# A change to a kernel

A Trainium2 kernel in raw Bass. Each change is traced through the code before it is run; then its result is given, and at the end why.

## The inputs

From the reference program:

~~~python
D_MODEL = 1024
BATCH = 1
SEQ = 256
DEPTH = 1
CHUNK = 64
Q_BLOCK = 128
TOKEN_BLOCK = 128
EPS = 1e-6
SB_HEADS = 8
SB_HEAD_DIM = 64
SB_WIDTH = SB_HEADS * SB_HEAD_DIM
MLA_HEADS = 8
MLA_NOPE_DIM = 64
MLA_ROPE_DIM = 32
MLA_QK_DIM = MLA_NOPE_DIM + MLA_ROPE_DIM
MLA_V_DIM = 64
MLA_Q_RANK = 384
MLA_KV_RANK = 256
MLA_WIDTH = MLA_HEADS * MLA_V_DIM
ROPE_THETA = 10000.0
MIX_WIDTH = SB_WIDTH + MLA_WIDTH
IN_SPLITS = (SB_WIDTH, 2 * SB_WIDTH, 3 * SB_WIDTH,
             3 * SB_WIDTH + MLA_Q_RANK,
             3 * SB_WIDTH + MLA_Q_RANK + MLA_KV_RANK)
IN_PROJ_WIDTH = 3 * SB_WIDTH + MLA_Q_RANK + MLA_KV_RANK + MLA_ROPE_DIM
PEER_HEADS = 8
PEER_N_KEYS = 128
PEER_N_EXPERTS = PEER_N_KEYS * PEER_N_KEYS
PEER_KEY_DIM = 256
PEER_HALF_DIM = PEER_KEY_DIM // 2
PEER_TOPK = 16
DEPTH_2 = 2
GRID_W = 64
CTX_LEN = 256
FOURIER_WIDTH = D_MODEL // 4
FOURIER_GROUPS = 4
FOURIER_GROUP_DIM = FOURIER_WIDTH // FOURIER_GROUPS
DIFF_WIDTH = D_MODEL - FOURIER_WIDTH
def setup_inputs(seed=0):
    out = dict(first_inputs(seed))
    for name, value in second_inputs(seed + 1).items():
        if name != "x":
            out[name + "_2"] = value
    return out
def setup_inputs(seed=0):
    import zlib
    import numpy as np
    out = dict(_drawn_inputs(seed))
    spreads = {}
    factors = {'cq_norm': 5.559,
     'ckv_norm': 3.715,
     'q_norm': 4.879,
     'k_norm': 4.94,
     'sb_out_norm': 4.996,
     'mla_out_norm': 5.003,
     'ffn_norm': 8.0,
     'peer_w_q': 4.932,
     'peer_sub_keys': 4.917,
     'peer_u': 5.431,
     'peer_v': 4.919,
     'mix_norm_g_2': 2.792,
     'ev_lambda_q2_2': 8.0,
     'ev_lambda_k2_2': 8.0,
     'ev_subln_g_2': 25.98,
     'od_pw1_b_2': 43.292,
     'od_dw_b_2': 34.499,
     'od_ln_g_2': 91.336,
     'od_ln_b_2': 200.0,
     'od_pw2_b_2': 156.907,
     'ada_b_2': 3.474,
     'ffn_norm_g_2': 8.0,
     'ev_lambda_q1_2': 6.025,
     'ev_lambda_k1_2': 3.77}
    for name, (base, spread) in spreads.items():
        noise = np.random.default_rng([zlib.crc32(name.encode()), seed]).standard_normal(out[name].shape)
        drawn = base * np.exp(spread * noise) if base else spread * noise
        out[name] = __import__('jax').numpy.asarray(drawn.astype(out[name].dtype))
    for name, factor in factors.items():
        out[name] = (out[name] * factor).astype(out[name].dtype)
    return out
~~~

## The kernel

This version passes the check below. Parts that the changes do not touch are left out, as marked.

~~~python
from contextlib import ExitStack
import numpy as np
import concourse.bass as bass
from concourse import mybir
ALU = mybir.AluOpType
ACT = mybir.ActivationFunctionType
F32 = mybir.dt.float32
F32R = mybir.dt.float32r
I32 = mybir.dt.int32
U32 = mybir.dt.uint32
AX = mybir.AxisListType
P = 128
T = 256
TB = T // P
D = 1024
KC = D // P
# ... lines 17 to 19 left out
QKD, NOPE, ROPE = 96, 64, 32
ATT = 3 * P
# ... lines 22 to 24 left out
H2, VD = 6, 128
S2 = 2 * T
FF = 2816
# ... lines 28 to 33 stand in the diff
NB = 4
LAMBDA_INIT = 0.2
FF_PEEL, FF_UNROLL, FF_LOOPS = 3, 4, 4
# ... lines 37 to 45 stand in the diff
    t += [("uq", c) for c in range(3)] + [("ukv", c) for c in range(2)]
    t += [("ada", c) for c in range(32, NADA)]
    t += [("wo", c) for c in range(8)]
# ... lines 49 to 52 left out
    t += [("eo", c) for c in range(8)]
    for layer in range(2):
        if layer:
            t += [("pw1", c) for c in range(16)] + [("pw2", c) for c in range(8)]
# ... lines 57 to 88 left out
def plan_groups():
# ... lines 90 to 122 left out
            g.append((what, i))
    g += [("sn", p) for p in range(3)] + [("eo", c) for c in range(4)]
# ... lines 125 to 131 stand in the diff
    g.append(("norm", 12))
    return g
TILES = plan_tiles()
GROUPS = plan_groups()
TILE_NO = {name: n for n, name in enumerate(TILES)}
GROUP_NO = {name: n for n, name in enumerate(GROUPS)}
# ... lines 138 to 170 left out
def build(nc, d):
    with ExitStack() as ctx:
        def sb(name, shape, dt=F32):
            return ctx.enter_context(nc.sbuf_tensor(name, shape, dt))
        def sem(name):
            return ctx.enter_context(nc.semaphore(name))
# ... lines 177 to 181 left out
        x = sb("x", [P, KC, T])
        hh = sb("hh", [P, KC, T], F32R)
        hl = sb("hl", [P, KC, T], F32R)
        sq = sb("sq", [P, 2048])
# ... lines 186 to 190 left out
        prm = sb("prm", [P, pn])
        cst = sb("cst", [P, cn])
        pos_i = sb("pos_i", [P, TB], I32)
        ms = sb("ms", [P, T])
        rms = sb("rms", [P, T])
        rinv = sb("rinv", [P, T])
# ... lines 197 to 203 stand in the diff
        acc = [ctx.enter_context(nc.psum_tensor(f"acc{i}", [P, 512], F32)) for i in range(4)]
        def par(name):
            return prm[:, po[name][0]:po[name][1]]
        def con(name):
            return cst[:, co[name][0]:co[name][1]]
        ident, ones, iota = con("ident"), con("ones"), con("iota")
        ntri, nones, mask = con("ntri"), con("nones"), con("mask")
        def cut(spec, base=0):
            out, at = {}, base
            for name, n in spec:
                out[name] = arena[:, at:at + n]
                at += n
            assert at <= J * T, at
            return out
        a1 = cut([("sbq", 1024), ("sbk", 1024), ("sbv", 1024), ("cq", 768), ("ckv", 512), ("kpe", 64),
# ... lines 219 to 225 stand in the diff
        cq = a1["cq"].rearrange("p (c t) -> p c t", t=T)
        ckv = a1["ckv"].rearrange("p (c t) -> p c t", t=T)
        kpe = a1["kpe"].rearrange("p (b n) -> p b n", b=TB)
        cqn = a1["cqn"].rearrange("p (c t) -> p c t", t=T)
        ckvn = a1["ckvn"].rearrange("p (c t) -> p c t", t=T)
        two = {k: a1[k].rearrange("p (b n) -> p b n", b=2) for k in ("az", "sp", "spm", "dd", "la", "pa", "E", "PT")}
        sbT = a1["sbT"].rearrange("p (c t) -> p c t", t=T)
        mlaT = a1["mlaT"].rearrange("p (c t) -> p c t", t=T)
        mixed = a1["mixed"].rearrange("p (c t) -> p c t", t=T)
        qt = a1["qt"].rearrange("p (b h e) -> p b h e", b=TB, h=H1)
        kt = a1["kt"].rearrange("p (b h e) -> p b h e", b=TB, h=H1)
        vt = a1["vt"].rearrange("p (b h e) -> p b h e", b=TB, h=H1)
        qkT = a1["qkT"].rearrange("p (h n) -> p h n", h=H1)
        tsq = a1["tsq"].rearrange("p (n e) -> p n e", e=QKD)
        rope_t = a1["rope"].rearrange("p (k n) -> p k n", k=6)
# ... lines 241 to 255 left out
        c2o, c2n = offsets(CONSTS2)
# ... lines 257 to 271 left out
        aT = a3["aT"].rearrange("p (s t) -> p s t", s=4)
        oT = a3["oT"].rearrange("p (h t) -> p h t", h=H2)
# ... lines 274 to 284 stand in the diff
        low_by_pool, low_by_dve = sem("low_by_pool"), sem("low_by_dve")
        tile_used = sem("tile_used")
# ... lines 287 to 296 left out
        act_step, dve_step, pool_step = sem("act_step"), sem("dve_step"), sem("pool_step")
# ... lines 298 to 313 left out
        c_silu = sem("c_silu")
        router_max = sem("router_max")
        router_exp = sem("router_exp")
# ... lines 317 to 322 stand in the diff
        neg_max2 = sem("neg_max2")
        diff_probs = sem("diff_probs")
# ... lines 325 to 329 left out
        silued = sem("silued")
        final = sem("final")
# ... lines 332 to 337 stand in the diff
            eng.wait_ge(tile_used, at(it, per, split_no, n + 1))
        def split_high(n, it=None, per=0):
# ... lines 340 to 344 left out
            nc.scalar.activation(wh[:, q % 2, :], ring[:, s, :], ACT.Copy).then_inc(high_ready, 1)
        def split_low(eng, n, it=None, per=0):
# ... lines 347 to 353 left out
        def low_ready(eng, n, it=None, per=0):
# ... lines 355 to 360 left out
        def full(eng, name):
            b = GROUP_NO[name] % NB
            if name in LAST_TILE:
                used(eng, LAST_TILE[name])
            else:
                eng.wait_ge(bank_full[b], bank_fills(name))
            return psr[b]
        def drains(ins, name):
            return ins.then_inc(bank_drained[GROUP_NO[name] % NB], 1)
        def drained(eng, name):
            b, u = use(GROUP_NO[name], NB)
            eng.wait_ge(bank_drained[b], u + 1)
        def sm(b, k):
            return stat[:, b, k:k + 1]
        def pair_done(eng, name, base, hd):
            if hd % 2 == 0:
                eng.wait_ge(half_out, base + hd // 2 + 1)
# ... lines 378 to 397 left out
        def _(sp):
# ... lines 399 to 403 left out
            def released(n, it=None, per=0):
# ... lines 405 to 407 left out
                elif kind == "ada":
                    sp.wait_ge(ada_used, c + 1)
# ... lines 410 to 455 left out
        def _(pe):
            mm = nc.tensor.matmul
            g_at = [0]
            def bank(name):
                assert GROUPS[g_at[0]] == name, (GROUPS[g_at[0]], name)
                b, u = use(g_at[0], NB)
                g_at[0] += 1
                if u:
                    pe.wait_ge(bank_drained[b], u)
                return psr[b]
            def fills(ins, name):
                ins.then_inc(bank_full[GROUP_NO[name] % NB], 1)
# ... lines 468 to 494 left out
            def split_product(n, products, starts=(), low_first=False, it=None, per=0):
                b = split_no(n) % 2
                pe.wait_ge(high_ready, at(it, per, split_no, n) + 1)
                for q, (out, w0, hi, lo) in enumerate(products):
                    mm(out, wh[:, b, w0:w0 + P], hi, start=(q in starts), stop=False, skip_group_check=True)
                    if not low_first:
                        mm(out, wh[:, b, w0:w0 + P], lo, start=False, stop=False, skip_group_check=True)
                low_ready(pe, n, it, per)
                for out, w0, hi, lo in products:
                    if low_first:
                        mm(out, wh[:, b, w0:w0 + P], lo, start=False, stop=False, skip_group_check=True)
                    last = mm(out, wl[:, b, w0:w0 + P], hi, start=False, stop=True, skip_group_check=True)
                last.then_inc(tile_used, 1)
# ... lines 508 to 520 stand in the diff
            fills(mm(ps[:, 0:2], ones[0:64, :], small[0:64, 0:2], start=True, stop=True), ("lam",))
            norm(0, KC)
            pe.wait_ge(normed, 1)
            for c in range(9):
                ps = bank(("in", c))
# ... lines 526 to 529 left out
                else:
                    features(ps, "in", c, h, (0,))
                    w = w8(tile("in", 17))
                    for tb in range(TB):
                        for k in range(KC):
                            last = mm(ps[:, T + tb * ROPE:T + (tb + 1) * ROPE], h[:, k, tb * P:(tb + 1) * P],
# ... lines 536 to 539 left out
            pe.wait_ge(c_silu, 1)
# ... lines 541 to 591 left out
            for step, (what, hd) in enumerate(mla_order()):
# ... lines 593 to 600 left out
                elif what == "s":
                    ps = bank(("s", hd))
                    drained(pe, ("qkT", hd))
# ... lines 604 to 606 left out
                elif what == "pT":
                    ps = bank(("pT", hd))
                    pe.wait_ge(probs, hd + 1)
                    for n in range(3):
                        last = nc.tensor.transpose(ps[:, n * P:(n + 1) * P], two["E"][:, hd % 2, n * P:(n + 1) * P],
                                                   ident)
                    fills(last, ("pT", hd))
                else:
                    if hd % 2 == 0:
                        ps_o = bank(("mo", hd // 2))
                    drained(pe, ("pT", hd))
                    a = two["PT"][:, hd % 2, :]
                    mm(ps_o[r:r + 64, 0:T], vt[:, 0, hd, :], a[:, 0:T], start=True, stop=False,
                       skip_group_check=True)
                    last = mm(ps_o[r:r + 64, P:T], vt[:, 1, hd, :], a[:, T:ATT], start=False, stop=True,
                              skip_group_check=True)
                    if hd % 2:
                        fills(last, ("mo", hd // 2))
# ... lines 625 to 630 stand in the diff
                ps = bank(("wo", c))
                fills(features(ps, "wo", c, mixed), ("wo", c))
            norm(5, KC)
            pe.wait_ge(normed, 6)
            for c in range(8):
                ps = bank(("pq", c))
                fills(features(ps, "pq", c, h), ("pq", c))
# ... lines 638 to 640 left out
            for tb in range(TB):
                for q in range(4):
                    ps = bank(("ss", tb, q))
                    for m in range(4):
                        last = mm(ps[:, m * P:(m + 1) * P], qT[:, 4 * q + m, tb * P:(tb + 1) * P],
# ... lines 646 to 680 left out
            def expert_out(it=None, first=False):
                for j in range(KC):
                    pe.wait_ge(c_low, j + 1 if it is None else it * KC + (j + 1))
# ... lines 684 to 762 left out
            def ffn(layer):
                per = 3 * FF_UNROLL
                def up(what, f, it):
# ... lines 766 to 769 left out
                def down(f, it):
                    q = NF * layer + f
                    pe.wait_ge(fg_low, q + 1 if it is None else it * FF_UNROLL + (q + 1))
                    split_product(TILE_NO["d", layer, f],
                                  [(acc[c // 2][:, (c % 2) * T:(c % 2 + 1) * T], c * P, fgh[:, f % 2, :], fgl[:, f % 2, :])
                                   for c in range(KC)], range(0, KC, 2) if f == 0 else (), it=it, per=per)
                def step(f, it=None):
                    up("a", f, it)
                    up("b", f, it)
                    if f:
                        down(f - 1, it)
                over_ff(pe, step)
# ... lines 782 to 786 left out
            norm(9, KC)
            pe.wait_ge(normed, 10)
# ... lines 789 to 796 stand in the diff
            norm(10, KC)
            pe.wait_ge(silued, 1)
            for c in range(4):
                ps = bank(("pw2", c))
                fills(features(ps, "pw2", c, cv), ("pw2", c))
# ... lines 802 to 807 left out
        def _(act):
            st = Steps(act, act_step)
            A = nc.scalar.activation
            def norm(k, src, n, waits, prev=None):
                for s, v in waits:
                    if v is None:
# ... lines 814 to 816 left out
                if prev is not None:
# ... lines 818 to 820 left out
                drained(act, ("norm", k))
                A(rms[:, :], ms[:, :], ACT.Sqrt).then_inc(root, 1)
# ... lines 823 to 829 stand in the diff
            A(rope_t[:, 4, 0:64], rope_t[:, 3, 0:64], ACT.Sin).then_inc(sincos, 1)
            def h_highs(k):
# ... lines 832 to 837 stand in the diff
                    ins = A(sbq[:, 2 * c:2 * c + 2, :], ps[:, :], ACT.Copy, scale=SBD ** -0.5)
                elif c < 4:
                    ins = A(sbk[:, 2 * c - 4:2 * c - 2, :], ps[:, :], ACT.Copy)
                elif c < 6:
                    ins = A(sbv[:, :, (c - 4) * T:(c - 3) * T], ps[:, :].rearrange("p (b n) -> p b n", b=TB), ACT.Copy)
                elif c == 6:
                    ins = A(cq[:, 0:2, :], ps[:, :], ACT.Copy)
                elif c == 7:
                    A(cq[:, 2, :], ps[:, 0:T], ACT.Copy).then_inc(act_step, 1)
                    st.n += 1
                    ins = A(ckv[:, 0, :], ps[:, T:2 * T], ACT.Copy)
                else:
                    A(ckv[:, 1, :], ps[:, 0:T], ACT.Copy).then_inc(act_step, 1)
# ... lines 851 to 858 stand in the diff
                        act.wait_ge(fails, i - 1)
                    az = two["az"][:, b, :]
                    st.do(A(az, ps[:, 0:ATT], ACT.Abs))
# ... lines 862 to 870 stand in the diff
                    drains(A(sbT[:, c, :], ps[:, 0:T], ACT.Copy), ("o", c))
            act.wait_ge(act_step, st.n)
# ... lines 873 to 880 left out
            for hf in range(2):
                for tb in range(TB):
                    ps = full(act, ("uq", tb, hf))
                    drains(A(qt[:, tb, 4 * hf:4 * hf + 4, :], ps[:, 0:384].rearrange("p (h e) -> p h e", h=4),
                             ACT.Copy), ("uq", tb, hf))
            for hf in range(2):
                for tb in range(TB):
                    ps = full(act, ("ukv", tb, hf))
                    kv = ps[:, :].rearrange("p (h e) -> p h e", h=4)
                    A(kt[:, tb, 4 * hf:4 * hf + 4, 0:NOPE], kv[:, :, 0:NOPE], ACT.Copy).then_inc(act_step, 1)
                    st.n += 1
                    drains(A(vt[:, tb, 4 * hf:4 * hf + 4, :], kv[:, :, NOPE:2 * NOPE], ACT.Copy), ("ukv", tb, hf))
# ... lines 893 to 903 stand in the diff
                    act.wait_ge(neg_max, hd + 1)
                    if hd >= 2:
                        full(act, ("pT", hd - 2))
                    for n, (lo, hi) in enumerate(((0, P), (P, ATT))):
                        ins = A(two["E"][:, b, lo:hi], ps[:, lo:hi], ACT.Exp, scale=QKD ** -0.5,
                                bias=sm(b, 2 + n), accum_out=sm(b, 4 + n))
                        if n == 0:
                            ins.then_inc(act_step, 1)
# ... lines 912 to 926 stand in the diff
            norm(5, x[:, :, :], KC, [(("wo", 3), None)], prev=("norm", 4))
            rootof(5)
            h_highs(5)
            for c in range(8):
                ps = full(act, ("pq", c))
                drains(A(qT[:, 2 * c:2 * c + 2, :], ps[:, :], ACT.Copy), ("pq", c))
            split_high(TILE_NO["u", 0])
            split_high(TILE_NO["u", 1])
            for tb in range(TB):
                for q in range(4):
                    ps = full(act, ("ss", tb, q))
                    drains(A(sc[:, tb, 4 * q:4 * q + 4, :], ps[:, :].rearrange("p (m n) -> p m n", n=NKEY), ACT.Copy),
# ... lines 939 to 956 left out
            for n in range(2):
                ps = full(act, ("rt", n))
                drains(A(rT[:, :, n * P:(n + 1) * P], ps[:, 0:3 * P].rearrange("p (q t) -> p q t", q=3), ACT.Copy),
# ... lines 960 to 964 left out
            def c_highs(j, it=None):
                a = j * T if it is None else it * (KC * T) + j * T
                part = arena[:, a:a + T] if it is None else arena[:, bass.ds(a, T)]
                A(hh[:, j % KC, :], part, ACT.Copy).then_inc(c_high, 1)
# ... lines 969 to 972 left out
            def step(j, it=None):
# ... lines 974 to 986 left out
            for c in range(3):
                ps = full(act, ("k", c))
                drains(A(kall[:, 2 * c:2 * c + 2, T:S2], ps[:, :].rearrange("p (h t) -> p h t", h=2), ACT.Copy), ("k", c))
                ps = full(act, ("kc", c))
                drains(A(kall[:, 2 * c:2 * c + 2, 0:T], ps[:, :].rearrange("p (h t) -> p h t", h=2), ACT.Copy), ("kc", c))
            for c in range(3):
                ps = full(act, ("v2", c))
                drains(A(vall[:, 2:4, c * T:(c + 1) * T], ps[:, :].rearrange("p (b n) -> p b n", b=2), ACT.Copy), ("v2", c))
                ps = full(act, ("vc", c))
                drains(A(vall[:, 0:2, c * T:(c + 1) * T], ps[:, :].rearrange("p (b n) -> p b n", b=2), ACT.Copy), ("vc", c))
            for c in range(3):
                ps = full(act, ("q", c))
                drains(A(qf[:, 2 * c:2 * c + 2, :], ps[:, :].rearrange("p (h t) -> p h t", h=2), ACT.Copy), ("q", c))
            ps = full(act, ("f", 0))
            drains(A(fT[:, :, :], ps[:, :].rearrange("p (h t) -> p h t", h=2), ACT.Copy), ("f", 0))
            for tb in range(TB):
                ps = full(act, ("fy", tb))
                drains(A(Y[:, tb, :], ps[:, :], ACT.Copy), ("fy", tb))
            ps = full(act, ("fz", 0))
            drains(A(ZT[:, :, :], ps[:, :].rearrange("p (h t) -> p h t", h=2), ACT.Copy), ("fz", 0))
            ps = full(act, ("fw", 0))
            drains(A(mix2[:, 6:8, :], ps[:, :].rearrange("p (h t) -> p h t", h=2), ACT.Copy), ("fw", 0))
            for i in range(2 * H2 + 3):
                if i < 2 * H2:
                    b = i % 2
                    act.wait_ge(neg_max2, i + 1)
                    for c in range(2):
# ... lines 1014 to 1017 left out
                        drains(A(E01[c][:, b, :], ps[:, :], ACT.Exp, scale=SBD ** -0.5,
                                 bias=sm(b, 2 + c), accum_out=sm(b, 4 + c)), ("s2", i, c))
                if 2 <= i < 2 * H2 + 2:
# ... lines 1021 to 1024 left out
                    drains(A(aT[:, :, (n % 2) * P:(n % 2 + 1) * P], ps[:, :].rearrange("p (s t) -> p s t", s=4),
                             ACT.Copy), ("aT", n))
                if i >= 3 and i % 2 == 0:
                    hd = (i - 4) // 2
                    ps = full(act, ("o2", hd))
                    drains(A(oT[:, hd, :], ps[:, 0:T], ACT.Copy), ("o2", hd))
# ... lines 1031 to 1036 left out
            def ffn(layer):
# ... lines 1038 to 1042 left out
                def step(f, it=None):
# ... lines 1044 to 1046 left out
                    A(fs[:, f % 2, :], psr[b][:, 0:T], ACT.Silu).then_inc(bank_drained[b], 1)
                    ahead(("b", layer, f), it)
                    q = NF * layer + f + 1
                    act.wait_ge(gated, q if it is None else it * FF_UNROLL + q)
                    if f >= 2:
                        used(act, TILE_NO["d", layer, f - 2], it, per)
                    A(fgh[:, f % 2, :], fg[:, f % 2, :], ACT.Copy).then_inc(fg_high, 1)
                    if f:
                        ahead(("d", layer, f - 1), it)
                over_ff(act, step)
            norm(8, x[:, :, :], KC, [(("eo", 3), None)], prev=("norm", 7))
# ... lines 1058 to 1064 left out
            pb = par("pw1_b")
            for c in range(8):
                ps = full(act, ("pw1", c))
# ... lines 1068 to 1073 stand in the diff
            act.wait_ge(normed, 11)
            A(cv[:, :, :], xc[:, :, :], ACT.Silu).then_inc(silued, 1)
            norm(11, x[:, :, :], KC, [(x_added, X_ADDS["pw2"])], prev=("norm", 10))
# ... lines 1077 to 1084 left out
        def _(dve):
            V = nc.vector
            st = Steps(dve, dve_step)
            TT, TS, STT = V.tensor_tensor, V.tensor_scalar, V.scalar_tensor_tensor
            def norm(k, n=D):
                ps = full(dve, ("norm", k))
                drains(TS(ms[:, :], ps[:, 0:T], 1.0 / n, EPS, ALU.mult, ALU.add), ("norm", k))
# ... lines 1092 to 1139 left out
            for i in range(H1 + 2):
# ... lines 1141 to 1146 left out
                if i < H1:
# ... lines 1148 to 1154 left out
                    drains(TT(two["dd"][:, b, :], ps[:, 0:ATT], sp_, ALU.subtract), ("z", i))
                if 1 <= i <= H1:
# ... lines 1157 to 1159 left out
                    drains(TT(two["la"][:, hd % 2, :], ps[:, 0:ATT], two["dd"][:, hd % 2, :], ALU.add), ("t", hd))
# ... lines 1161 to 1169 left out
            for n, (src, gname) in enumerate(((qt, "q_norm"), (kt, "k_norm"))):
# ... lines 1171 to 1182 left out
                TS(hm, hm, 1.0 / QKD, EPS, ALU.mult, ALU.add).then_inc(head_ms, 1)
# ... lines 1184 to 1200 left out
            for i in range(H1 + 2):
                if 1 <= i <= H1:
# ... lines 1203 to 1208 left out
                    TS(stat[:, b, 2:4], stat[:, b, 0:2], -QKD ** -0.5, None, ALU.mult).then_inc(neg_max, 1)
                if i >= 2:
# ... lines 1211 to 1216 left out
                    TS(e[:, P:ATT], e[:, P:ATT], sm(b, 7), None, ALU.mult).then_inc(probs, 1)
            norm(4, 512)
            apply(mlaT, mixed[:, 4:8, :], par("mla_out_norm"), 4, normed)
            for c in range(4):
                ps = full(dve, ("wo", c))
                xs = x[:, 2 * c:2 * c + 2, :]
                drains(TT(xs, ps[:, :].rearrange("p (c t) -> p c t", c=2), xs, ALU.add), ("wo", c))
# ... lines 1224 to 1243 left out
            for tb in range(TB):
# ... lines 1245 to 1253 left out
                TT(r_b[:, :, :], r_b[:, :, :], small[:, 40:48].unsqueeze(2).broadcast_to([P, PH, TOPK]),
                   ALU.subtract).then_inc(router_max, 1)
                flat = a2r["bu"].bitcast(U32)
                TS(r_au[:, 0, :], flat, 4, None, ALU.logical_shift_right)
                st.do(TS(r_au[:, 1, :], flat, 15, None, ALU.bitwise_and))
                st.do(V.tensor_copy(r_ab[:, :, :], r_au[:, :, :]))
                for c in range(2):
                    st.do(TT(oh, iota[:, 0:TOPK].unsqueeze(1).broadcast_to([P, PH * TOPK, TOPK]),
                             r_ab[:, c, :].unsqueeze(2).broadcast_to([P, PH * TOPK, TOPK]), ALU.is_equal))
                    o4 = a2["oh"].rearrange("p (h k a) -> p h k a", h=PH, k=TOPK)
                    st.do(TT(o4, o4, i_h[:, :, c, :].unsqueeze(2).broadcast_to([P, PH, TOPK, TOPK]), ALU.mult))
                    st.do(V.tensor_reduce(r_out[:, tb, c, :], oh, AX.X, ALU.add))
                dve.wait_ge(router_exp, tb + 1)
                st.do(V.tensor_reduce(small[:, 48:56], r_b[:, :, :], AX.X, ALU.add))
# ... lines 1268 to 1274 stand in the diff
            dve.wait_ge(ada_ready, 1)
            mg, fgn = par("mix_norm_g"), par("ffn_norm_g")
            for n, (layer, part, col, g) in enumerate(((0, 1, 1, mg), (0, 1, 0, mg), (0, 4, 0, fgn),
                                                       (1, 1, 0, mg), (1, 4, 0, fgn))):
                st.do(STT(out=gsc[:, n, :], in0=mod(layer, part, col), scalar=1.0,
                          in1=g[:, 8 * layer:8 * layer + 8], op0=ALU.add, op1=ALU.mult))
# ... lines 1281 to 1284 left out
            def weighted_rows(t, b):
                for g in range(GB):
                    TS(oneA[:, b, g, :], iota, rT[:, 0, bass.ds(t + g, 1)], rT[:, 2, bass.ds(t + g, 1)],
# ... lines 1288 to 1310 left out
            def c_lows(j, it=None):
                a = j * T if it is None else it * (KC * T) + j * T
                part = arena[:, a:a + T] if it is None else arena[:, bass.ds(a, T)]
                dve.wait_ge(c_high, j + 1 if it is None else it * KC + (j + 1))
                TT(hl[:, j % KC, :], part, hh[:, j % KC, :], ALU.subtract).then_inc(c_low, 1)
            def step(j, it=None):
# ... lines 1317 to 1328 left out
            for c in range(4):
                xs = x[:, 2 * c:2 * c + 2, :]
                TT(xs, acc[c][:, :].rearrange("p (c t) -> p c t", c=2), xs, ALU.add).then_inc(x_added, 1)
# ... lines 1332 to 1350 left out
            for i in range(2 * H2 + 1):
                if i < 2 * H2:
# ... lines 1353 to 1357 left out
                    TS(stat[:, b, 2:4], stat[:, b, 0:2], -SBD ** -0.5, None, ALU.mult).then_inc(neg_max2, 1)
# ... lines 1359 to 1369 left out
            for p_ in range(3):
                ps = full(dve, ("sn", p_))
                drains(TS(a3["osq"][:, p_ * 512:(p_ + 1) * 512], ps[:, :], 1.0 / VD, EPS, ALU.mult, ALU.add),
# ... lines 1373 to 1377 left out
            for c in range(4):
# ... lines 1379 to 1383 left out
                drains(ins, ("eo", c))
            def ffn(layer):
                per = 3 * FF_UNROLL
                def step(f, it=None):
# ... lines 1388 to 1397 left out
                    dve.wait_ge(fg_high, q if it is None else it * FF_UNROLL + q)
                    TT(fgl[:, f % 2, :], fg[:, f % 2, :], fgh[:, f % 2, :], ALU.subtract).then_inc(fg_low, 1)
                over_ff(dve, step)
                split_low(nc.vector, TILE_NO["d", layer, NF - 1])
                used(dve, TILE_NO["d", layer, NF - 1])
                for f in range(KC):
                    STT(out=x[:, f, :], in0=acc[f // 2][:, (f % 2) * T:(f % 2 + 1) * T],
                        scalar=mod(layer, 5)[:, f:f + 1], in1=x[:, f, :], op0=ALU.mult, op1=ALU.add)\
                        .then_inc(x_added, 1)
            norm(8)
            drained(dve, ("eo", 3))
            modulate(x, h, gsc[:, 2, :], mod(0, 3), normed)
            h_lows(1)
            ffn(0)
            norm(9)
# ... lines 1413 to 1437 stand in the diff
            drained(dve, ("mean", 0))
            TT(xc[:, :, :], cv[:, :, :], ms[:, :].unsqueeze(1).broadcast_to([P, KC, T]), ALU.subtract)\
# ... lines 1440 to 1442 left out
            modulate(xc, xc, par("ln_g"), par("ln_b"), normed)
            for c in range(4):
                ps = full(dve, ("pw2", c))
                for m in range(2):
                    f = 2 * c + m
                    ins = TS(cv2[:, f, :], ps[:, m * T:(m + 1) * T], par("pw2_b")[:, f:f + 1],
                             mod(1, 2)[:, f:f + 1], ALU.add, ALU.mult)
                drains(ins, ("pw2", c))
            for c in range(4):
                drained(dve, ("pw2", c))
            TT(x[:, :, :], x[:, :, :], cv2[:, :, :], ALU.add).then_inc(x_added, 1)
# ... lines 1454 to 1460 left out
            apply(x, h, par("final_g"), KC, final)
        @block.gpsimd
        def _(pool):
            def lows(kind, n, count):
                with pool.Fori(0, count // 4) as it:
                    for i in range(4):
                        split_low(nc.gpsimd, n + i, it, 4)
            lows("u", TILE_NO["u", 0], J)
# ... lines 1469 to 1482 stand in the diff
    p = np.arange(P)
    t = np.arange(T)
    c = {"ident": np.eye(P), "ones": np.ones((P, P)), "iota": np.broadcast_to(p, (P, P)),
# ... lines 1486 to 1488 left out
    c["invf"] = np.broadcast_to(inv.astype(f), (P, 16))
# ... lines 1490 to 1509 left out
def kernel(**inputs):
# ... lines 1511 to 1516 left out
    pw1 = a["od_pw1_w_2"][0].reshape(KC, P, 2, KC, P).transpose(3, 2, 1, 0, 4)
    up = {n: np.ascontiguousarray(a[k].reshape(2, KC, P, NF, P).transpose(0, 3, 2, 1, 4)).reshape(2, NF, P, -1)
# ... lines 1519 to 1557 left out
        "pw1": np.ascontiguousarray(pw1).reshape(2 * KC, P, -1), "pw2": _by_tiles(a["od_pw2_w_2"][0]),
# ... lines 1559 to 1566 left out
~~~

## The check

Each version is built for the chip and then run in the instruction-level simulator with its race detector on. The run must end, and the outputs must be finite and agree with the reference within bounds. A version can fail by a data race, a semaphore race, a deadlock, NaN or inf, wrong values, a read of memory that it has not written, or a refusal by the build. The simulator fills memory that was never written with NaN and refuses most reads of bytes that still belong to an earlier tile. The race detector takes semaphore waits and drains, with what follows from them, as order. Queue order serves between TensorE's matmuls and transposes, except in the row-tile case below; on another engine it does not order a compute instruction's write after an earlier compute instruction's read, whatever the distance. It also counts as data races, when nothing orders them, two engines on one PSUM bank and 32-partition quadrant, reads included; two matmuls from different row tiles of one tiling mode into one bank and quadrant; and two Pool instructions in which different Q7 cores both read or both write the same 16 partitions, the cores being counted from each operand's start partition. A wait on an engine's compute instruction covers its earlier compute instructions. Most reads of SBUF or PSUM bytes last written under another tensor's name are refused, padding included.

## Change 1, to the kernel above

~~~diff
--- before.py
+++ after.py
@@ -28,6 +28,7 @@
 NF = FF // P
 CONV = 31
 PADL = CONV // 2
+PE_CONV = 2
 NADA = 96
 NS = 4
 SLOT = 1024
@@ -37,9 +38,9 @@
 GB = 4
 ROUND = 12582912.0
 def ada_after_sb(i):
-    return [("ada", n) for n in range(2 * i, 2 * i + 2)] if i < 16 else []
+    return [("ada", n) for n in range(2 * i, 2 * i + 2)] if 0 <= i < 16 else []
 def ada_after_mla(i):
-    return [("ada", n) for n in range(32 + 2 * i, 34 + 2 * i)] if i < 32 else []
+    return [("ada", n) for n in range(32 + 2 * i, 34 + 2 * i)] if 0 <= i < 32 else []
 def plan_tiles():
     t = [("in", c) for c in range(18)]
     t += [("ada", c) for c in range(32)]
@@ -125,7 +126,7 @@
     g.append(("norm", 8))
     g += [(x, 0, f) for f in range(NF) for x in ("fa", "fb")]
     g.append(("norm", 9))
-    g += [("pw1", c) for c in range(8)]
+    g += [("pw1", c) for c in range(8)] + [("conv", c) for c in range(KC - PE_CONV, KC)]
     g += [("mean", 0), ("norm", 10)] + [("pw2", c) for c in range(4)]
     g.append(("norm", 11))
     g += [(x, 1, f) for f in range(NF) for x in ("fa", "fb")]
@@ -197,7 +198,6 @@
         rT = sb("rT", [P, 3, T])
         ada = sb("ada", [P, NADA, 2])
         gsc = sb("gsc", [P, 5, KC])
-        csil = sb("csil", [P, KC, 2])
         small = sb("small", [P, 64])
         stat = sb("stat", [P, 2, 8])
         psr = [ctx.enter_context(nc.psum_tensor(f"psr{i}", [P, 512], F32)) for i in range(NB)]
@@ -219,7 +219,10 @@
                   ("az", 2 * ATT), ("sp", 2 * ATT), ("spm", 2 * ATT), ("dd", 2 * ATT), ("la", 2 * ATT),
                   ("pa", 2 * ATT), ("sbT", 1024), ("mlaT", 1024), ("mixed", 2048),
                   ("cqn", 768), ("ckvn", 512), ("qt", 1536), ("kt", 1536), ("vt", 1024),
-                  ("qkT", 4096), ("E", 2 * ATT), ("PT", 2 * ATT), ("tsq", 1536), ("rope", 6 * 256)])
+                  ("qkT", 4096), ("E", 2 * ATT), ("PT", 2 * ATT), ("tsq", 1536), ("rope", 6 * 256),
+                  ("csil", KC * 64), ("rows", 2 * P)])
+        csil = a1["csil"].rearrange("p (k n) -> p k n", k=KC)
+        rows = a1["rows"].rearrange("p (b n) -> p b n", b=2)
         sbq = a1["sbq"].rearrange("p (c t) -> p c t", t=T)
         sbk = a1["sbk"].rearrange("p (c t) -> p c t", t=T)
         sbv = a1["sbv"].rearrange("p (b n) -> p b n", b=TB)
@@ -274,11 +277,13 @@
         mix2 = a3["mix2"].rearrange("p (c t) -> p c t", t=T)
         fs = a3["fs"].rearrange("p (b t) -> p b t", b=2)
         fg = a3["fg"].rearrange("p (b t) -> p b t", b=2)
-        a4 = cut([("up", KC * (T + 2 * PADL)), ("cv", 2048), ("cv2", 2048), ("xc", 2048), ("sig", 512)], base=c2n + 4096)
+        a4 = cut([("up", KC * (T + 2 * PADL)), ("cv", 2048), ("cv2", 2048), ("xc", 2048), ("sig", 512),
+                  ("diag", 2 * CONV * P)], base=c2n + 4096)
         upad = a4["up"].rearrange("p (c n) -> p c n", c=KC)
         cv = a4["cv"].rearrange("p (c t) -> p c t", t=T)
         cv2 = a4["cv2"].rearrange("p (c t) -> p c t", t=T)
         xc = a4["xc"].rearrange("p (c t) -> p c t", t=T)
+        diag = a4["diag"].rearrange("p (c k n) -> p c k n", c=2, k=CONV)
         csig = a4["sig"].rearrange("p (b t) -> p b t", b=2)
         tile_ready = [sem(f"tile_ready{i}") for i in range(NS)]
         high_ready = sem("high_ready")
@@ -317,6 +322,8 @@
         routed = sem("routed")
         one_hot = sem("one_hot")
         ada_used = sem("ada_used")
+        rows_copied = sem("rows_copied")
+        columns_made = sem("columns_made")
         ada_ready = sem("ada_ready")
         x_added = sem("x_added")
         rotated = sem("rotated")
@@ -332,6 +339,7 @@
         half_out = sem("half_out")
         gates = sem("gates")
         padded = sem("padded")
+        diagonals = sem("diagonals")
         def use(n, k):
             return n % k, n // k
         def used(eng, n, it=None, per=0):
@@ -508,13 +516,22 @@
             def h_parts(k):
                 return hh[:, k, :], hl[:, k, :]
             def modulation(tiles):
-                for name in tiles:
-                    c = name[1]
+                if not tiles:
+                    return
+                pair = tiles[0][1] // 2
+                if pair >= 2:
+                    columns(pair - 2)
+                for m, name in enumerate(tiles):
                     w = w8(tile(*name))
                     for k in range(KC):
-                        last = mm(acc[0][:, 2 * c:2 * c + 2], w[:, k, :], csil[:, k, :],
-                                  start=(k == 0), stop=(k == KC - 1))
+                        last = mm(acc[2 + pair % 2][64 * m:64 * m + 64, 0:P], csil[:, k, :], w[:, k, :],
+                                  start=(k == 0), stop=(k == KC - 1), skip_group_check=True)
                     last.then_inc(ada_used, 1)
+            def columns(pair):
+                pe.wait_ge(rows_copied, pair + 1)
+                sel = ident.rearrange("p (b n) -> p b n", b=2)[:, :, 0:2]
+                mm(acc[0][:, 4 * pair:4 * pair + 4], rows[:, pair % 2, :], sel, start=True, stop=True)\
+                    .then_inc(columns_made, 1)
             pe.wait_ge(small_loaded, 48)
             ps = bank(("lam",))
             pe.wait_ge(lam_in, 1)
@@ -625,6 +642,8 @@
                     else:
                         last.then_inc(half_out, 1)
                 modulation(ada_after_mla(step))
+            columns(NADA // 2 - 2)
+            columns(NADA // 2 - 1)
             norm(4, 4)
             pe.wait_ge(normed, 5)
             for c in range(4):
@@ -789,8 +808,18 @@
             for c in range(8):
                 ps = bank(("pw1", c))
                 fills(features(ps, "pw1", c, h), ("pw1", c))
+            pe.wait_ge(diagonals, PE_CONV)
+            for c in range(KC - PE_CONV, KC):
+                ps = bank(("conv", c))
+                drained(pe, ("pw1", c))
+                for k in range(CONV):
+                    last = mm(ps[:, 0:T], diag[:, c - KC + PE_CONV, k, :], upad[:, c, k:k + T],
+                              start=(k == 0), stop=(k == CONV - 1))
+                fills(last, ("conv", c))
             ps = bank(("mean", 0))
             pe.wait_ge(conv_sum, 1)
+            for c in range(KC - PE_CONV, KC):
+                drained(pe, ("conv", c))
             for c in range(KC):
                 last = mm(ps[:, 0:T], ones, cv[:, c, :], start=(c == 0), stop=(c == KC - 1))
             fills(last, ("mean", 0))
@@ -823,7 +852,9 @@
             act.wait_ge(small_loaded, 48)
             norm(0, x[:, :, :], KC, [(x_loaded, 16)])
             rootof(0)
-            A(csil[:, :, :], par("cc").rearrange("p (k n) -> p k n", k=KC), ACT.Silu).then_inc(c_silu, 1)
+            A(csil.rearrange("p k (r n) -> p k r n", n=2),
+              par("cc").rearrange("p (k n) -> p k n", k=KC).unsqueeze(2).broadcast_to([P, KC, 32, 2]), ACT.Silu)\
+                .then_inc(c_silu, 1)
             ps = full(act, ("lam",))
             drains(A(small[:, 2:4], ps[:, 0:2], ACT.Exp), ("lam",))
             act.wait_ge(angles, 1)
@@ -832,6 +863,13 @@
                 act.wait_ge(normed, k + 1)
                 for q in range(2):
                     A(hh[:, 4 * q:4 * q + 4, :], h[:, 4 * q:4 * q + 4, :], ACT.Copy).then_inc(h_high, 1)
+            def copy_rows(tiles):
+                if tiles:
+                    pair = tiles[0][1] // 2
+                    act.wait_ge(ada_used, 2 * (pair + 1))
+                    if pair >= 2:
+                        act.wait_ge(columns_made, pair - 1)
+                    A(rows[:, pair % 2, :], acc[2 + pair % 2][:, 0:P], ACT.Copy).then_inc(rows_copied, 1)
             for c in range(9):
                 ps = full(act, ("in", c))
                 if c < 2:
@@ -851,8 +889,11 @@
                     st.n += 1
                     ins = A(kpe[:, :, :], ps[:, T:T + 64].rearrange("p (b n) -> p b n", b=TB), ACT.Copy)
                 drains(ins, ("in", c))
+            step = 0
             for i in range(H1 + 2):
                 if i < H1:
+                    copy_rows(ada_after_sb(step - 1))
+                    step += 1
                     b = i % 2
                     ps = full(act, ("z", i))
                     if i >= 2:
@@ -862,9 +903,14 @@
                     st.do(A(az, az, ACT.Exp, scale=-1.0))
                     A(az, az, ACT.Ln, bias=1.0).then_inc(log_part, 1)
                 if 1 <= i <= H1:
+                    copy_rows(ada_after_sb(step - 1))
+                    step += 1
                     hd = i - 1
                     drained(act, ("t", hd))
                     A(two["dd"][:, hd % 2, :], two["la"][:, hd % 2, :], ACT.Exp).then_inc(weights_in, 1)
+                if i >= 2:
+                    copy_rows(ada_after_sb(step - 1))
+                    step += 1
                 if i >= 2 and (i - 2) % 2 == 1:
                     c = (i - 2) // 2
                     ps = full(act, ("o", c))
@@ -893,11 +939,16 @@
             for n in range(2):
                 act.wait_ge(head_ms, n + 1)
                 A(small[:, 24 + 16 * n:40 + 16 * n], small[:, 8:24], ACT.Sqrt).then_inc(head_root, 1)
+            step = 0
             for i in range(H1 + 4):
                 if i < H1:
+                    copy_rows(ada_after_mla(step - 1))
+                    step += 1
                     ps = full(act, ("qkT", i))
                     drains(A(qkT[0:QKD, i, :], ps[0:QKD, :], ACT.Copy), ("qkT", i))
                 if 1 <= i <= H1:
+                    copy_rows(ada_after_mla(step - 1))
+                    step += 1
                     hd = i - 1
                     b = hd % 2
                     ps = full(act, ("s", hd))
@@ -912,15 +963,21 @@
                             st.n += 1
                     drains(ins, ("s", hd))
                 if 3 <= i < H1 + 3:
+                    copy_rows(ada_after_mla(step - 1))
+                    step += 1
                     hd = i - 3
                     ps = full(act, ("pT", hd))
                     if hd >= 2:
                         pair_done(act, "mo", H1 // 2, hd - 2)
                     drains(A(two["PT"][:, hd % 2, :], ps[:, 0:ATT], ACT.Copy), ("pT", hd))
+                if i >= 4:
+                    copy_rows(ada_after_mla(step - 1))
+                    step += 1
                 if i >= 4 and (i - 4) % 2 == 1:
                     c = (i - 4) // 2
                     ps = full(act, ("mo", c))
                     drains(A(mlaT[:, c, :], ps[:, 0:T], ACT.Copy), ("mo", c))
+            copy_rows(ada_after_mla(step - 1))
             drained(act, ("mo", 3))
             norm(4, mlaT[:, :, :], 4, [], prev=("norm", 3))
             rootof(4)
@@ -1068,6 +1125,9 @@
                 if c >= 2:
                     drained(act, ("pw1", c - 2))
                 A(csig[:, c % 2, :], ps[:, T:2 * T], ACT.Sigmoid, bias=pb[:, 2 * c + 1:2 * c + 2]).then_inc(gates, 1)
+            for c in range(KC - PE_CONV, KC):
+                ps = full(act, ("conv", c))
+                drains(A(cv[:, c, :], ps[:, 0:T], ACT.Identity, bias=par("dw_b")[:, c:c + 1]), ("conv", c))
             act.wait_ge(centred, 1)
             norm(10, xc[:, :, :], KC, [], prev=("norm", 9))
             rootof(10)
@@ -1268,7 +1328,7 @@
                 st.do(V.reciprocal(small[:, 48:56], small[:, 48:56]))
                 TT(r_out[:, tb, 2, :].rearrange("p (h k) -> p h k", h=PH), r_b[:, :, :],
                    small[:, 48:56].unsqueeze(2).broadcast_to([P, PH, TOPK]), ALU.mult).then_inc(routed, 1)
-            dve.wait_ge(ada_used, NADA)
+            dve.wait_ge(columns_made, NADA // 2)
             ada_b = par("ada_b")
             TT(ada[:, :, :], acc[0][:, 0:2 * NADA].rearrange("p (n c) -> p n c", c=2),
                ada_b.unsqueeze(2).broadcast_to([P, NADA, 2]), ALU.add).then_inc(ada_ready, 1)
@@ -1413,25 +1473,30 @@
             dve.wait_ge(x_added, X_ADDS["ffn0"])
             modulate(x, h, gsc[:, 3, :], mod(1, 0), normed)
             dve.wait_ge(padded, 1)
-            pb = par("pw1_b")
-            for c in range(KC):
+            pb, dw = par("pw1_b"), par("dw_w")
+            def gate(c):
                 ps = full(dve, ("pw1", c))
                 dve.wait_ge(gates, c + 1)
                 drains(STT(out=upad[:, c, PADL:PADL + T], in0=ps[:, 0:T], scalar=pb[:, 2 * c:2 * c + 1],
                            in1=csig[:, c % 2, :], op0=ALU.add, op1=ALU.mult), ("pw1", c))
-            for c in range(4, KC):
-                drained(dve, ("pw1", c))
-            dw = par("dw_w")
-            for c in range(KC):
-                TS(cv[:, c, :], upad[:, c, 0:T], dw[:, c * CONV:c * CONV + 1], par("dw_b")[:, c:c + 1],
-                   ALU.mult, ALU.add).then_inc(dve_step, 1)
-            with dve.Fori(1, CONV) as k:
-                for c in range(KC):
-                    dve.wait_ge(dve_step, k * KC + (st.n + c - KC + 1))
-                    STT(out=cv[:, c, :], in0=upad[:, c, bass.ds(k, T)], scalar=dw[:, bass.ds(k + c * CONV, 1)],
-                        in1=cv[:, c, :], op0=ALU.mult, op1=ALU.add).then_inc(dve_step, 1)
-            st.n += CONV * KC
+            def convolve(c0):
+                for c in (c0, c0 + 1):
+                    drained(dve, ("pw1", c))
+                    TS(cv[:, c, :], upad[:, c, 0:T], dw[:, c * CONV:c * CONV + 1], par("dw_b")[:, c:c + 1],
+                       ALU.mult, ALU.add).then_inc(dve_step, 1)
+                with dve.Fori(1, CONV) as k:
+                    for c in (c0, c0 + 1):
+                        dve.wait_ge(dve_step, k * 2 + (st.n + c - c0 - 1))
+                        STT(out=cv[:, c, :], in0=upad[:, c, bass.ds(k, T)], scalar=dw[:, bass.ds(k + c * CONV, 1)],
+                            in1=cv[:, c, :], op0=ALU.mult, op1=ALU.add).then_inc(dve_step, 1)
+                st.n += CONV * 2
+            for c0, gated_by_then in ((0, (0, 1)), (2, (2, 3, 4, 5)), (4, (6, 7))):
+                for c in gated_by_then:
+                    gate(c)
+                convolve(c0)
             dve.wait_ge(dve_step, st.n)
+            for c in range(KC - PE_CONV, KC):
+                drained(dve, ("conv", c))
             V.tensor_copy(small[:, 7:8], small[:, 6:7]).then_inc(conv_sum, 1)
             ps = full(dve, ("mean", 0))
             drains(TS(ms[:, :], ps[:, 0:T], 1.0 / D, None, ALU.mult), ("mean", 0))
@@ -1469,14 +1534,19 @@
             pool.wait_ge(x_added, X_ADDS["peer"])
             pool.dma_start(a3["cst2"], d["consts2"]).then_inc(late_loaded, 16)
             pool.dma_start(a3["ctx"], d["ctx"]).then_inc(late_loaded, 16)
+            drained(pool, ("eo", 3))
             def ffn(layer):
                 def step(f, it=None):
                     for what in ("a", "b"):
                         split_low(nc.gpsimd, TILE_NO[what, layer, f], it, 3 * FF_UNROLL)
                 over_ff(pool, step)
+            nc.gpsimd.memset(a4["up"], 0.0).then_inc(padded, 1)
             ffn(0)
-            drained(pool, ("eo", 3))
-            nc.gpsimd.memset(a4["up"], 0.0).then_inc(padded, 1)
+            dw = par("dw_w").rearrange("p (c k) -> p c k", c=KC)
+            for c in range(PE_CONV):
+                nc.gpsimd.tensor_tensor(diag[:, c, :, :], ident.unsqueeze(1).broadcast_to([P, CONV, P]),
+                                        dw[:, KC - PE_CONV + c, :].unsqueeze(2).broadcast_to([P, CONV, P]),
+                                        ALU.mult).then_inc(diagonals, 1)
             ffn(1)
 def constants():
     f = np.float32
~~~

### Trace

1. Hunks in order.
- `PE_CONV = 2`; the `ada_after_*` helpers now return an empty list for negative steps.
- Two groups `("conv", 6)` and `("conv", 7)` are added after `pw1`.
- Tensor `csil` is dropped. Arena views `csil` (512 words) and `rows` (256) are added to a1, and `diag` (7936) to a4.
- New semaphores are `rows_copied`, `columns_made` and `diagonals`.
- PE: `modulation` swaps its operands and writes acc[2]/acc[3]. `columns` writes acc[0]. Two channels are convolved by diagonal matmuls.
- ACT: broadcast `csil`, `copy_rows` before every attention step, and conv drains with bias.
- DVE: waits `columns_made`; gates and taps are interleaved for channels 0 to 5.
- Pool: the `eo` wait and the memset move before `ffn(0)`; `diag` is built after it.

2. Space. a1 through `rope` sums to 3072 + 768 + 512 + 64 + 4608 + 4096 + 1280 + 4096 + 4096 + 1536 + 1536 + 1536 = 27200 words, and the two additions reach 27968. a4 is 2288 + 6144 + 512 + 7936 = 16880 words above `c2n + 4096`. `J` and `c2n` are in left-out lines, so neither total can be set against the `assert at <= J * T`.

3. Modulation values. `csil[:, k, :]` is [128, 64] with column j holding condition j % 2. The output is [64, 128] at partition 64m, with rows alternating the two conditions. m=0 writes quadrants 0 and 1, m=1 quadrants 2 and 3. Does m=1's `start` wipe m=0? The Trainium skill's PSUM page limits the clear to the quadrants written, so no. Both use all 128 contraction rows, so no row tiles differ.

4. Transposing back. `sel` takes identity columns 0, 1, 64, 65, so `rows.T @ sel` gives acc[0] columns 4p+0..3 = tile 2p conditions 0 and 1, then tile 2p+1. That is the (n c) order read by `acc[0][:, 0:2 * NADA].rearrange("p (n c) -> p n c", c=2)`. The clear by each single-matmul `start` leaves older data intact, and nothing accumulates in that bank before DVE has read it. The operand has free shape [2, 2] against output [4]: 4 elements each; no shown rule refuses it.

5. Reuse of acc[2], acc[3] and `rows`. Pair 0: PE writes acc[2], `ada_used` reaches 2, ACT copies to rows[0], `rows_copied` 1. Pair 1 uses acc[3]. Pair 2: `columns(0)` waits `rows_copied` 1 before acc[2] is rewritten; ACT then waits `ada_used` 6 and `columns_made` 1 before rewriting rows[0]. Pair 47: `columns(45)` waits 46; ACT waits 96 and `columns_made` 46. The tail issues columns 46 and 47, so DVE's wait for 48 is reachable. PE and ACT never share a bank at once.

6. Can the new ACT waits close a cycle? ACT's step s copies pair s-1, which PE issues after its step s-1. ACT counts 8+8+8 = 24 stick-breaking steps and 8·4 = 32 MLA steps; copy 15 falls at step 16, and copy 47 after the loop. PE's modulation for pair p needs only copy p-2. The tightest place is `if hd >= 2: full(act, ("pT", hd - 2))` inside ACT's score step: with pT lagging as ACT's loop has it, PE reaches pT one step later, passing modulation s, which needs copy s-2, already made. Bodies of `mla_order` and the PE stick-breaking order are left out; if they match ACT's order there is no cycle.

7. `csil` in the arena. ACT writes all 512 words before `c_silu`, PE waits `c_silu` 1. The last readers, the ada matmuls, precede `norm(4, 4)` on PE; later arena owners follow through normed results. The ACT input is [P, 8, 32, 2] with a zero step, three free dims, in SBUF, and is legal.

8. Gates and taps. DVE gates 0 and 1, convolves 0 and 1, then gates 2 to 5. PE's `pw1` 6 waits for `pw1` 2 drained, which comes after the first convolve: only delayed. ACT's sigmoid c waits drained c-2, so sigmoids 2 and 3 go on gates 0 and 1, and 4 and 5 on gates 2 and 3. Nothing waits backwards.

9. Loop counts in `convolve`. Two TS raise `dve_step` to n+2. k=1: waits n+1 and n+2. k=2: n+3 and n+4. k=30: n+59 and n+60. Total 2 + 60 = 62 = `CONV * 2`. Each in-place STT thus waits for the previous tap of its own channel. `drained(dve, ("pw1", c))` closes the read of `upad` after the gate's write.

10. PE convolution. Out[f, t] = sum over k of dw[f, k]·upad[f, t+k], matching the DVE taps k = 0..30; dw_b is added once by ACT's Identity. The diagonal index c-8+2 is 0 and 1, and Pool fills those with channels 6 and 7. PE waits `diagonals` 2 and `drained(pe, ("pw1", c))`, and DVE had waited `padded`, so edges are zeros. The conv groups reuse the banks of `pw1` 4 and 5, gated before the wait for 6. Order of `bank` calls equals GROUPS.

11. Readers of `cv` 6 and 7. The `mean` matmuls follow `drained(pe, ("conv", c))`; DVE's subtraction follows its own conv waits. PE's `conv_sum` covers channels 0 to 5. The later bank numbers shift by two, but the printed ffn code takes them from GROUP_NO; the left-out lines of `bank_fills` cannot be judged.

12. Pool. The memset of `up` now runs right after `eo` 3 drained, instead of after the lows. The last users of the mixer's data in that region precede that drain. Could it hit `fs` or `fg`? Before, it ran after only Pool's own lows, while ACT and DVE could still be on the last gate, so a passing version suggests that `up` is clear of them; the a3 layout itself is unseen. Moving the `eo` wait ahead of the lows delays only ffn tiles, on which `eo` does not depend.

13. `diag` is different: it extends a4 from 8944 to 16880 words past its base, and Pool writes it after issuing its own layer-0 lows, with gates possibly still using `fs` and `fg`. Does that span meet them? Their offsets are in left-out lines, so this stays an open possibility of a race. The operands themselves, `ident` and `dw` broadcast to [P, 31, 128], are SBUF on all sides and all start at partition 0, so Q7 cores keep their own partitions.

14. Weighing. No printed line shows a fault: counts, banks, selection columns and buffer rotations agree. The riskiest new access is Pool's write of `diag` beside a running `ffn(0)`; no printed line closes its distance from `fs` and `fg`, while its PE read is closed by `pe.wait_ge(diagonals, PE_CONV)`. The riskiest rotation is acc[2]/acc[3], closed by `pe.wait_ge(rows_copied, pair + 1)`. The forecast is a pass, with a data race on `diag` as the main alternative.

Verdict before the run: it passes the check (chance of passing: 68 in 100).

### Result

The version passed the check.

## Why change 1 passed

A near version was refused by the build:

~~~text
ValueError: I-9993 (InstTensorCopy): ins[0], tensor 'acc2', is in PSUM, which the Pool engine (nc.gpsimd) cannot read or write, and the compiler refuses it. Issue this instruction on nc.vector or nc.scalar, or give it a tensor in SBUF
  line 1619, in kernel: build(nc, d)
  line 1502, in build: @block.gpsimd
  line 1513, in _: copy_rows(0)
  line 1512, in copy_rows: nc.gpsimd.tensor_copy(rows[:, i, :], acc[2 + i][:, 0:P]).then_inc(rows_copied, 1)
~~~

From that version to this one (the hunks that bear on the fault; 9 others are left out):

~~~diff
--- before.py
+++ after.py
@@ -865,4 +864,11 @@
                 for q in range(2):
                     A(hh[:, 4 * q:4 * q + 4, :], h[:, 4 * q:4 * q + 4, :], ACT.Copy).then_inc(h_high, 1)
+            def copy_rows(tiles):
+                if tiles:
+                    pair = tiles[0][1] // 2
+                    act.wait_ge(ada_used, 2 * (pair + 1))
+                    if pair >= 2:
+                        act.wait_ge(columns_made, pair - 1)
+                    A(rows[:, pair % 2, :], acc[2 + pair % 2][:, 0:P], ACT.Copy).then_inc(rows_copied, 1)
             for c in range(9):
                 ps = full(act, ("in", c))
@@ -1506,14 +1531,4 @@
                     for i in range(4):
                         split_low(nc.gpsimd, n + i, it, 4)
-            def copy_rows(i, it=None):
-                pool.wait_ge(ada_used, 2 * (i + 1) if it is None else it * 4 + 2 * (i + 1))
-                if it is not None:
-                    pool.wait_ge(columns_made, it * 2 + (i - 1))
-                nc.gpsimd.tensor_copy(rows[:, i, :], acc[2 + i][:, 0:P]).then_inc(rows_copied, 1)
-            copy_rows(0)
-            copy_rows(1)
-            with pool.Fori(1, NADA // 4) as it:
-                copy_rows(0, it)
-                copy_rows(1, it)
             lows("u", TILE_NO["u", 0], J)
             pool.wait_ge(x_added, X_ADDS["peer"])
~~~

The tightest place is carrying each [128, 128] row block from PSUM to SBUF while PE refills the other bank. The copy reads `acc[2 + pair % 2][:, 0:P]`, so its engine must reach PSUM. Here it is `A(rows[:, pair % 2, :], ...)` on ScalarE. The near version issued it as `nc.gpsimd.tensor_copy(rows[:, i, :], acc[2 + i][:, 0:P])`, and the build refused I-9993 because `ins[0]`, tensor 'acc2', is in PSUM. The rule comes from the message and from the Trainium skill's PSUM page: GpSimd cannot read or write PSUM. Removing Pool's `copy_rows` and adding ACT's removes that operand.

On ACT the copy sits inside the attention order, so its waits must not block PE. `columns(pair - 2)` needs only a copy two pairs back. Pair 47 waits `rows_copied` 46, and ACT waits `columns_made` 46 before refilling `rows[1]`. The build refused the near version, so its Pool loop over the later pairs never ran. Reads and writes of acc[2] and acc[3] are ordered by `ada_used` and `rows_copied`.

On a chip. No chip run of this version is shown, and a pass in the simulator leaves that open.

The trace in hindsight. The forecast was right. Step 5 decided it: it follows the bank and buffer rotation through pair 47. No step asked whether the engine copying from `acc` may reach PSUM, which is what the near version failed on. Step 6 is loose: "step s copies pair s-1" and "modulation s, which needs copy s-2" hold in the first loop only; in the MLA loop step s copies pair 15 + s, and pair 16 + s needs copy 14 + s. The result, on the simulator, settles the doubts on space in step 2, the PE order in step 6, `bank_fills` in step 11, and `diag` against `fs` and `fg` in step 13. Steps 2, 6, 11, 12 and 13 rested on left-out lines. Step 11 also says that the printed ffn code takes its banks from GROUP_NO; the printed ffn lines show only `psr[b]` and `bank_drained[b]`, and where `b` comes from is left out.

To carry over. When a copy out of PSUM is added or moved, check first that its engine can reach PSUM, then that its waits fit that engine's existing order.
